# Later placement of the RWKV low-rank activations, and an earlier hand-over of the gate products in `rwkv_prepare`

A Trainium2 kernel in raw Bass, reviewed for correctness before it was run.

## The reference

~~~python
import math
import jax
import jax.numpy as jnp
from jax import lax
import numpy as np
D_MODEL = 1024
BATCH = 1
SEQ = 512
DEPTH = 2
N_MIXERS = 4
HEAD_DIM = 64
GROUP_WIDTH = D_MODEL // N_MIXERS
GROUP_HEADS = GROUP_WIDTH // HEAD_DIM
DIFF_DIM = HEAD_DIM // 2
ROPE_THETA = 10000.0
Q_BLOCK = 128
GDN_CHUNK = 64
CONV_K = 4
D_FF = ((8 * D_MODEL // 3 + 255) // 256) * 256
RWKV_DECAY_LORA = 64
RWKV_A_LORA = 64
RWKV_V_LORA = 32
RWKV_G_LORA = 160
N_MOD = 9
EPS = 1e-6
LNX_EPS = 64e-5
SPLIT_SIZES = (
    3 * GROUP_WIDTH,
    3 * GROUP_WIDTH,
    3 * GROUP_WIDTH,
    GROUP_HEADS, GROUP_HEADS, GROUP_WIDTH,
    GROUP_WIDTH, GROUP_WIDTH, GROUP_WIDTH,
    RWKV_DECAY_LORA, RWKV_A_LORA, RWKV_G_LORA,
)
RWKV_START = 9 * GROUP_WIDTH + 2 * GROUP_HEADS + GROUP_WIDTH
kernel_name = "hybrid_parallel_heads_diff_stick_gdn_rwkv7_macaron_adaln"
def rms_norm(x, gain, eps=EPS):
    xf = x.astype(jnp.float32)
    y = xf * lax.rsqrt(jnp.mean(xf * xf, axis=-1, keepdims=True) + eps)
    return (y * gain.astype(jnp.float32)).astype(x.dtype)
def l2_norm(x, eps=EPS):
    xf = x.astype(jnp.float32)
    return (xf * lax.rsqrt(jnp.sum(xf * xf, axis=-1, keepdims=True) + eps)).astype(x.dtype)
def modulate(h, gain, shift, scale):
    return rms_norm(h, gain) * (1 + scale) + shift
def swiglu(h, w13, w2):
    gate, up = jnp.split(h @ w13, 2, axis=-1)
    return (jax.nn.silu(gate) * up) @ w2
def split_cols(y, sizes):
    out, start = [], 0
    for s in sizes:
        out.append(y[..., start:start + s])
        start += s
    return out
def rope_tables(seq, dim):
    inv = ROPE_THETA ** (-jnp.arange(0, dim, 2, dtype=jnp.float32) / dim)
    ang = jnp.arange(seq, dtype=jnp.float32)[:, None] * inv[None, :]
    return jnp.cos(ang), jnp.sin(ang)
def apply_rope(x, cos, sin):
    extra = (1,) * (x.ndim - 3)
    cos = cos.reshape(cos.shape[:1] + extra + cos.shape[1:]).astype(x.dtype)
    sin = sin.reshape(sin.shape[:1] + extra + sin.shape[1:]).astype(x.dtype)
    x1, x2 = jnp.split(x, 2, axis=-1)
    return jnp.concatenate([x1 * cos - x2 * sin, x2 * cos + x1 * sin], axis=-1)
def token_shift_mix(y, mu):
    prev = jnp.pad(y, ((0, 0), (1, 0), (0, 0)))[:, :-1]
    return y + (prev - y) * mu
def causal_depthwise_conv(x, w):
    K, C = w.shape
    return lax.conv_general_dilated(
        x, w[:, None, :].astype(x.dtype), window_strides=(1,), padding=[(K - 1, 0)],
        dimension_numbers=("NWC", "WIO", "NWC"), feature_group_count=C)
def mixer_diff_attention(qkv, qk_g, lam_vec, subln_g, lambda_init, cos, sin):
    B_, S_ = qkv.shape[:2]
    q, k, v = jnp.split(qkv, 3, axis=-1)
    q = q.reshape(B_, S_, GROUP_HEADS, 2, DIFF_DIM)
    k = k.reshape(B_, S_, GROUP_HEADS, 2, DIFF_DIM)
    v = v.reshape(B_, S_, GROUP_HEADS, HEAD_DIM)
    q = apply_rope(rms_norm(q, qk_g[0]), cos, sin)
    k = apply_rope(rms_norm(k, qk_g[1]), cos, sin)
    lf = lam_vec.astype(jnp.float32)
    lam = jnp.exp(jnp.sum(lf[0] * lf[1])) - jnp.exp(jnp.sum(lf[2] * lf[3])) + lambda_init
    scale = DIFF_DIM ** -0.5
    outs = []
    for i in range(S_ // Q_BLOCK):
        q0, q1 = i * Q_BLOCK, (i + 1) * Q_BLOCK
        s = jnp.einsum("bqhcd,bkhcd->bhcqk", q[:, q0:q1], k[:, :q1]).astype(jnp.float32) * scale
        mask = jnp.arange(q1)[None, :] <= (q0 + jnp.arange(Q_BLOCK))[:, None]
        p = jax.nn.softmax(jnp.where(mask, s, -jnp.inf), axis=-1)
        w = p[:, :, 0] - lam * p[:, :, 1]
        outs.append(jnp.einsum("bhqk,bkhd->bqhd", w.astype(v.dtype), v[:, :q1]))
    o = jnp.concatenate(outs, axis=1)
    o = rms_norm(o, subln_g) * (1.0 - lambda_init)
    return o.reshape(B_, S_, GROUP_WIDTH)
def mixer_stick_breaking(qkv):
    B_, S_ = qkv.shape[:2]
    q, k, v = [t.reshape(B_, S_, GROUP_HEADS, HEAD_DIM) for t in jnp.split(qkv, 3, axis=-1)]
    scale = HEAD_DIM ** -0.5
    outs = []
    for i in range(S_ // Q_BLOCK):
        q0, q1 = i * Q_BLOCK, (i + 1) * Q_BLOCK
        z = jnp.einsum("bqhd,bkhd->bhqk", q[:, q0:q1], k[:, :q1]).astype(jnp.float32) * scale
        strict = jnp.arange(q1)[None, :] < (q0 + jnp.arange(Q_BLOCK))[:, None]
        log_keep = jnp.where(strict, jax.nn.log_sigmoid(-z), 0.0)
        between = lax.cumsum(log_keep, axis=3, reverse=True) - log_keep
        a = jnp.where(strict, jnp.exp(jax.nn.log_sigmoid(z) + between), 0.0)
        outs.append(jnp.einsum("bhqk,bkhd->bqhd", a.astype(v.dtype), v[:, :q1]))
    return jnp.concatenate(outs, axis=1).reshape(B_, S_, GROUP_WIDTH)
def gated_delta_rule(q, k, v, g, beta):
    B_, S_, H, Dk = k.shape
    Dv = v.shape[-1]
    C = GDN_CHUNK
    n = S_ // C
    def chunks(t):
        t = t.astype(jnp.float32).reshape((B_, n, C, H) + t.shape[3:])
        return jnp.moveaxis(t, 3, 1)
    q, k, v, beta = chunks(q), chunks(k), chunks(v), chunks(beta)
    g = jnp.cumsum(chunks(g), axis=-1)
    kb = k * beta[..., None]
    vb = v * beta[..., None]
    incl = jnp.tril(jnp.ones((C, C), bool))
    strict = jnp.tril(jnp.ones((C, C), bool), -1)
    diff = g[..., :, None] - g[..., None, :]
    decay = jnp.where(incl, jnp.exp(jnp.where(incl, diff, 0.0)), 0.0)
    A = jnp.where(strict, jnp.einsum("bhnid,bhnjd->bhnij", kb, k) * decay, 0.0)
    rhs = jnp.concatenate([vb, kb * jnp.exp(g)[..., None]], axis=-1)
    sol = lax.linalg.triangular_solve(A + jnp.eye(C, dtype=A.dtype), rhs, left_side=True,
                                      lower=True, unit_diagonal=True)
    u, w = sol[..., :Dv], sol[..., Dv:]
    qk = jnp.einsum("bhnid,bhnjd->bhnij", q, k) * decay
    q_dec = q * jnp.exp(g)[..., None]
    k_dec = k * jnp.exp(g[..., -1:] - g)[..., None]
    g_last = jnp.exp(g[..., -1])
    xs = (jnp.moveaxis(u, 2, 0), jnp.moveaxis(w, 2, 0), jnp.moveaxis(qk, 2, 0),
          jnp.moveaxis(q_dec, 2, 0), jnp.moveaxis(k_dec, 2, 0), jnp.moveaxis(g_last, 2, 0))
    def step(S, inp):
        u_i, w_i, qk_i, qd_i, kd_i, gl_i = inp
        v_new = u_i - jnp.einsum("bhck,bhkv->bhcv", w_i, S)
        o = jnp.einsum("bhck,bhkv->bhcv", qd_i, S) + jnp.einsum("bhij,bhjv->bhiv", qk_i, v_new)
        S = S * gl_i[..., None, None] + jnp.einsum("bhck,bhcv->bhkv", kd_i, v_new)
        return S, o
    S0 = jnp.zeros((B_, H, Dk, Dv), jnp.float32)
    _, o = lax.scan(step, S0, xs)
    return jnp.transpose(o, (1, 0, 3, 2, 4)).reshape(B_, S_, H, Dv)
def mixer_gated_deltanet(qkv, beta_raw, decay_raw, gate, conv_w, a_log, dt_bias, norm_g):
    B_, S_ = qkv.shape[:2]
    qkv = jax.nn.silu(causal_depthwise_conv(qkv, conv_w))
    q, k, v = [t.reshape(B_, S_, GROUP_HEADS, HEAD_DIM) for t in jnp.split(qkv, 3, axis=-1)]
    q = l2_norm(q) * (HEAD_DIM ** -0.5)
    k = l2_norm(k)
    beta = jax.nn.sigmoid(beta_raw.astype(jnp.float32))
    g = -jnp.exp(a_log.astype(jnp.float32)) * jax.nn.softplus(
        decay_raw.astype(jnp.float32) + dt_bias.astype(jnp.float32))
    o = gated_delta_rule(q, k, v, g, beta).astype(qkv.dtype)
    o = rms_norm(o, norm_g) * jax.nn.silu(gate.reshape(B_, S_, GROUP_HEADS, HEAD_DIM))
    return o.reshape(B_, S_, GROUP_WIDTH)
def wkv7(r, w, k, v, a, b):
    B_, S_, H, N = r.shape
    xs = tuple(jnp.moveaxis(t, 1, 0) for t in (r, w, k, v, a, b))
    def step(S, inp):
        r_t, w_t, k_t, v_t, a_t, b_t = inp
        sa = jnp.einsum("bhij,bhj->bhi", S, a_t)
        S = S * w_t[:, :, None, :] + sa[..., None] * b_t[..., None, :] + v_t[..., None] * k_t[..., None, :]
        return S, jnp.einsum("bhij,bhj->bhi", S, r_t)
    _, y = lax.scan(step, jnp.zeros((B_, H, N, N), jnp.float32), xs)
    return jnp.moveaxis(y, 0, 1)
def mixer_rwkv7(rcols, v_first, w0, w_up, a0, a_up, g_up, k_k, k_a, r_k, lnx_w, lnx_b,
                v0=None, vmix_up=None):
    r, k, v, wd, ad, gd = rcols[:6]
    B_, S_ = r.shape[:2]
    dtype = r.dtype
    f32 = jnp.float32
    w_log = -jax.nn.softplus(-(w0 + jnp.tanh(wd) @ w_up).astype(f32)) - 0.5
    decay = jnp.exp(-jnp.exp(w_log))
    a = jax.nn.sigmoid((a0 + ad @ a_up).astype(f32))
    g = (jax.nn.sigmoid(gd) @ g_up).astype(f32)
    if v_first is None:
        v_first = v
    else:
        v = v + (v_first - v) * jax.nn.sigmoid(v0 + rcols[6] @ vmix_up)
    def heads(t):
        return t.reshape(B_, S_, GROUP_HEADS, HEAD_DIM)
    kk = heads(l2_norm(heads(k * k_k)).astype(f32).reshape(B_, S_, GROUP_WIDTH))
    k = k.astype(f32) * (1 + (a - 1) * k_a.astype(f32))
    r_h, k_h, v_h, a_h = heads(r.astype(f32)), heads(k), heads(v.astype(f32)), heads(a)
    y = wkv7(r_h, heads(decay), k_h, v_h, -kk, kk * a_h)
    mean = jnp.mean(y, axis=-1, keepdims=True)
    var = jnp.mean(jnp.square(y - mean), axis=-1, keepdims=True)
    lnx_w_h = lnx_w.astype(f32).reshape(GROUP_HEADS, HEAD_DIM)
    lnx_b_h = lnx_b.astype(f32).reshape(GROUP_HEADS, HEAD_DIM)
    y = (y - mean) * lax.rsqrt(var + LNX_EPS) * lnx_w_h + lnx_b_h
    y = y + jnp.sum(r_h * k_h * r_k.astype(f32), axis=-1, keepdims=True) * v_h
    o = (y.reshape(B_, S_, GROUP_WIDTH) * g).astype(dtype)
    return o, v_first
def setup_inputs(seed: int = 0) -> dict:
    key = jax.random.key(seed)
    keys = jax.random.split(key, 64)
    counter = [0]
    def nk():
        counter[0] += 1
        return keys[counter[0] - 1]
    def nrm(shape, scale):
        return jax.random.normal(nk(), shape, jnp.float32) * scale
    def unif(shape, lo, hi):
        return jax.random.uniform(nk(), shape, jnp.float32, lo, hi)
    L, D, GW, H, F = DEPTH, D_MODEL, GROUP_WIDTH, GROUP_HEADS, D_FF
    P = sum(SPLIT_SIZES)
    P_RWKV = P - RWKV_START
    dt = jnp.exp(unif((L, H), math.log(1e-3), math.log(1e-1)))
    return {
        "x": nrm((BATCH, SEQ, D), 1.0),
        "c": nrm((BATCH, D), 1.0),
        "ada_w": nrm((L, D, N_MOD * D), 0.5 * D ** -0.5),
        "ada_b": nrm((L, N_MOD * D), 0.01),
        "norm_g": 1.0 + nrm((L, 3, D), 0.02),
        "ffn_w13": nrm((L, 2, D, 2 * F), D ** -0.5),
        "ffn_w2": nrm((L, 2, F, D), F ** -0.5),
        "w_in": nrm((L, D, P), D ** -0.5),
        "w_out": nrm((L, N_MIXERS * GW, D), (N_MIXERS * GW) ** -0.5),
        "diff_qk_g": 1.0 + nrm((L, 2, DIFF_DIM), 0.02),
        "diff_lambda": nrm((L, 4, DIFF_DIM), 0.1),
        "diff_subln_g": 1.0 + nrm((L, HEAD_DIM), 0.02),
        "gdn_conv_w": nrm((L, CONV_K, 3 * GW), CONV_K ** -0.5),
        "gdn_a_log": jnp.log(unif((L, H), 1.0, 16.0)),
        "gdn_dt_bias": dt + jnp.log(-jnp.expm1(-dt)),
        "gdn_norm_g": 1.0 + nrm((L, HEAD_DIM), 0.02),
        "rwkv_mu": unif((L, P_RWKV), 0.0, 1.0),
        "rwkv_w0": unif((L, GW), -6.0, 0.0),
        "rwkv_w_up": nrm((L, RWKV_DECAY_LORA, GW), 0.1),
        "rwkv_a0": nrm((L, GW), 0.1),
        "rwkv_a_up": nrm((L, RWKV_A_LORA, GW), 0.5 * RWKV_A_LORA ** -0.5),
        "rwkv_g_up": nrm((L, RWKV_G_LORA, GW), RWKV_G_LORA ** -0.5),
        "rwkv_k_k": 0.85 + nrm((L, GW), 0.05),
        "rwkv_k_a": 1.0 + nrm((L, GW), 0.05),
        "rwkv_r_k": nrm((L, H, HEAD_DIM), 0.1),
        "rwkv_lnx_w": 1.0 + nrm((L, GW), 0.05),
        "rwkv_lnx_b": nrm((L, GW), 0.01),
        "rwkv_vmix_down": nrm((L - 1, D, RWKV_V_LORA), D ** -0.5),
        "rwkv_vmix_mu": unif((L - 1, RWKV_V_LORA), 0.0, 1.0),
        "rwkv_v0": nrm((L - 1, GW), 0.1),
        "rwkv_vmix_up": nrm((L - 1, RWKV_V_LORA, GW), 0.5 * RWKV_V_LORA ** -0.5),
    }
def reference(x, c, ada_w, ada_b, norm_g, ffn_w13, ffn_w2, w_in, w_out, diff_qk_g,
              diff_lambda, diff_subln_g, gdn_conv_w, gdn_a_log, gdn_dt_bias, gdn_norm_g,
              rwkv_mu, rwkv_w0, rwkv_w_up, rwkv_a0, rwkv_a_up, rwkv_g_up, rwkv_k_k, rwkv_k_a,
              rwkv_r_k, rwkv_lnx_w, rwkv_lnx_b, rwkv_vmix_down, rwkv_vmix_mu, rwkv_v0,
              rwkv_vmix_up):
    B_, S_, D_ = x.shape
    cos, sin = rope_tables(S_, DIFF_DIM)
    cond = jax.nn.silu(c)
    h = x
    v_first = None
    for l in range(DEPTH):
        mod = (cond @ ada_w[l] + ada_b[l]).reshape(B_, N_MOD, 1, D_)
        sh1, sc1, g1, sh2, sc2, g2, sh3, sc3, g3 = [mod[:, i] for i in range(N_MOD)]
        hn = modulate(h, norm_g[l, 0], sh1, sc1)
        h = h + 0.5 * g1 * swiglu(hn, ffn_w13[l, 0], ffn_w2[l, 0])
        hn = modulate(h, norm_g[l, 1], sh2, sc2)
        if l == 0:
            w_in_l, sizes, mu = w_in[l], SPLIT_SIZES, rwkv_mu[l]
        else:
            w_in_l = jnp.concatenate([w_in[l], rwkv_vmix_down[l - 1]], axis=1)
            sizes = SPLIT_SIZES + (RWKV_V_LORA,)
            mu = jnp.concatenate([rwkv_mu[l], rwkv_vmix_mu[l - 1]])
        proj = hn @ w_in_l
        cols = split_cols(proj, sizes)
        lambda_init = 0.8 - 0.6 * math.exp(-0.3 * l)
        o_a = mixer_diff_attention(cols[0], diff_qk_g[l], diff_lambda[l], diff_subln_g[l],
                                   lambda_init, cos, sin)
        o_b = mixer_stick_breaking(cols[1])
        o_c = mixer_gated_deltanet(cols[2], cols[3], cols[4], cols[5], gdn_conv_w[l],
                                   gdn_a_log[l], gdn_dt_bias[l], gdn_norm_g[l])
        rcols = split_cols(token_shift_mix(proj[..., RWKV_START:], mu), sizes[6:])
        if l == 0:
            o_d, v_first = mixer_rwkv7(rcols, None, rwkv_w0[l], rwkv_w_up[l], rwkv_a0[l],
                                       rwkv_a_up[l], rwkv_g_up[l], rwkv_k_k[l], rwkv_k_a[l],
                                       rwkv_r_k[l], rwkv_lnx_w[l], rwkv_lnx_b[l])
        else:
            o_d, v_first = mixer_rwkv7(rcols, v_first, rwkv_w0[l], rwkv_w_up[l], rwkv_a0[l],
                                       rwkv_a_up[l], rwkv_g_up[l], rwkv_k_k[l], rwkv_k_a[l],
                                       rwkv_r_k[l], rwkv_lnx_w[l], rwkv_lnx_b[l],
                                       rwkv_v0[l - 1], rwkv_vmix_up[l - 1])
        mixed = jnp.concatenate([o_a, o_b, o_c, o_d.astype(o_a.dtype)], axis=-1)
        h = h + g2 * (mixed @ w_out[l])
        hn = modulate(h, norm_g[l, 2], sh3, sc3)
        h = h + 0.5 * g3 * swiglu(hn, ffn_w13[l, 1], ffn_w2[l, 1])
    return h
_drawn_inputs = setup_inputs
def setup_inputs(seed=0):
    import zlib
    import numpy as np
    out = dict(_drawn_inputs(seed))
    spreads = {}
    factors = {'ada_b': 3.947,
     'norm_g': 5.769,
     'diff_qk_g': 8.0,
     'diff_lambda': 3.213,
     'diff_subln_g': 200.0,
     'gdn_norm_g': 26.76,
     'rwkv_w_up': 6.228,
     'rwkv_a0': 8.0,
     'rwkv_k_k': 200.0,
     'rwkv_k_a': 6.003,
     'rwkv_lnx_w': 45.394,
     'rwkv_lnx_b': 200.0,
     'rwkv_vmix_down': 3.846,
     'rwkv_vmix_mu': 8.0,
     'rwkv_v0': 39.449,
     'rwkv_vmix_up': 3.851}
    for name, (base, spread) in spreads.items():
        noise = np.random.default_rng([zlib.crc32(name.encode()), seed]).standard_normal(out[name].shape)
        drawn = base * np.exp(spread * noise) if base else spread * noise
        out[name] = jnp.asarray(drawn.astype(out[name].dtype))
    for name, factor in factors.items():
        out[name] = (out[name] * factor).astype(out[name].dtype)
    return out
~~~

## The kernel before

This version passed the check below.

Parts that the change does not touch are left out, as marked.

~~~python
from contextlib import ExitStack
import math
import numpy as np
import concourse.bass as bass
from concourse import mybir
F32 = mybir.dt.float32
ALU = mybir.AluOpType
ACT = mybir.ActivationFunctionType
AX = mybir.AxisListType
D, S, L = 1024, 512, 2
P = 128
KT = D // P
F = ((8 * D // 3 + 255) // 256) * 256
FT = F // P
TT = S // P
C = 64
EPS, LNX_EPS = 1e-6, 64e-5
NEG = -1.0e30
SLOT, RING = 2048, 2
F32R = mybir.dt.float32r
FH = FT // 2
ADA = 9 * D // 256
ADA_FIRST = 2 * D // 256
X_HI = 44
PARAMS = {}
# ... lines 26 to 32 left out
NPARAM = _at
LORA = {"wa": 0, "g": 256, "gv": 512}
NLORA = 768
CONSTS = {}
# ... lines 37 to 44 left out
NCONST = _at
FREE = 30
DIFF_Q, DIFF_K, DIFF_V = 0, 2, 4
ST_Q, ST_K, ST_V = 6, 8, 10
GDN_IN, ROWS, GATE = 12, 18, 19
R_, K_, V_, WDAD, GD, GDVM = 21, 23, 25, 27, 28, 29
V_FIRST = 52
CONV, SHIFT = 30, 36
RB, GDIF, GG = 38, 39, 40
ROPE = 50
LORA_U = 50
GQ, GK = 0, 2
G_KBT, G_QDT, G_VBN, G_KBEG, G_KDN = 12, 14, 4, 6, 8
R_AT, R_BT, R_KT, R_RT, R_AN, R_BN, R_KN, R_VN = 10, 30, 32, 21, 34, 36, 38, 16
BONUS, R_GATE = 40, 42
NT, X_BD, XT_BD, NS = 44, 46, 48, 50
QT, AAK, QRK, U_, T_, DZ = 23, 25, 26, 27, 28, 29
W_BD, DM, DI, U0, WT, QT2, QRK2, ZZ, NS2 = 0, 2, 3, 4, 6, 8, 10, 11, 12
W_IN_UNITS = [(128 * i, 128) for i in range(18)] + [(2304, 8)] + [(2312 + 128 * i, 128) for i in range(10)] + [(3592, 64)]
# ... lines 64 to 104 left out
def rope():
    inv = (10000.0 ** (-np.arange(0, 32, 2, dtype=np.float32) / np.float32(32))).astype(np.float32)
    ang = np.arange(S, dtype=np.float32)[:, None] * inv[None, :]
    return np.stack([np.tile(np.cos(ang).T, (8, 1)), np.tile(np.sin(ang).T, (8, 1))], 1).astype(np.float32)
def trunk(nc, x_t, cond, params, lora, consts, rope_t, w_ada_start, w_ada_next, w_ada, w_13, w_2, w_proj, w_out, out_t):
    with ExitStack() as ctx:
# ... lines 111 to 146 left out
        ps = ctx.enter_context(nc.psum_tensor("ps", [P, 8, 512], F32))
        signals = {}
        def sem(name):
            for a, b in (("ffn1_", "ffn_"), ("ffn2_", "ffn_"), ("mix_", "proj_"), ("dq_", "r_")):
                name = name.replace(a, b)
            if name not in signals:
                signals[name] = ctx.enter_context(nc.semaphore(name))
# ... lines 154 to 261 left out
        START_GROUP = (0, 1, 2, 2, 3, 3, 4, 4)
# ... lines 263 to 351 left out
        def ffn(n, stage, ada):
# ... lines 353 to 358 left out
            with nc.Block(no_gpsimd_drain=True) as block:
# ... lines 360 to 367 left out
                def _(pe):
# ... lines 369 to 377 left out
                    for f in range(FT):
                        w = weights.take(pe, stage, f)
                        if f >= 2:
                            pe.wait_ge(sem(f"{stage}_mul"), f - 1)
                        for up in range(2):
                            mm = product(pe, bank(2 * (f % 2) + up),
                                         [(part(w, 2 * k + up), x_parts(k)) for k in range(KT)],
                                         f"{stage}_xlo" if f + up == 0 else None)
                        mm.then_inc(sem(f"{stage}_gate_up"), 1)
                        columns(f)
# ... lines 388 to 491 left out
        def projection():
            n_u = len(W_IN_UNITS)
            with nc.Block(no_gpsimd_drain=True) as block:
# ... lines 495 to 513 left out
                def _(act):
                    norm_act(act, 1, "proj")
                    for u in range(0, n_u, 2):
# ... lines 517 to 520 left out
                        if u == ROWS + 2:
                            act.wait_ge(sem("proj_copied_act"), ROWS // 2 + 1)
                            act.activation(rb, raw, ACT.Sigmoid).then_inc(sem("g_rows"), 1)
                        if u == ROWS + 4:
                            act.wait_ge(sem("g_x"), 1)
# ... lines 526 to 567 left out
        def diff_attention():
            SQ, RS, VN, PR, WTT = FREE, FREE + 4, FREE + 18, FREE + 10, FREE + 16
            DEPTH = 3
# ... lines 571 to 576 left out
            with nc.Block(no_gpsimd_drain=True) as block:
# ... lines 578 to 585 left out
                def _(pe):
# ... lines 587 to 593 left out
                            .then_inc(sem("dq_rot"), 1)
                    pe.wait_ge(sem("dq_rs"), 4)
                    for p in range(2):
                        for t in range(TT):
                            tr = pe.transpose(bank(p, t * 128, t * 128 + 128), unit(DIFF_V + p, t * 128, t * 128 + 128),
                                              const("ident"))
                        tr.then_inc(sem("dv_t"), 1)
                    pe.wait_ge(sem("dq_ready"), 1)
                    pe.wait_ge(sem("dv_nat"), 2)
                    def scores(i):
                        hh, q = divmod(i, TT)
                        n = (q + 1) * 128
                        if i >= DEPTH:
                            pe.wait_ge(sem("d_exp"), 2 * (i - DEPTH + 1))
                        for c in range(2):
                            b = 2 * (i % DEPTH) + c
                            pe.matmul(bank(b, 0, n), comp(DIFF_Q, hh, c, q * 128, q * 128 + 128),
                                      comp(DIFF_K, hh, c, 0, n), start=True, stop=False, skip_group_check=True)
                        for c in range(2):
                            b = 2 * (i % DEPTH) + c
                            mm = pe.matmul(bank(b, n - 128, n), const("ident"), const("causal_add"), start=False,
                                           stop=True, skip_group_check=True)
                        mm.then_inc(sem("d_scores"), 1)
                    def turn(i):
                        hh, q = divmod(i, TT)
                        pe.wait_ge(sem("d_w"), i + 1)
                        if i:
                            pe.wait_ge(sem("d_wtc"), i)
                        for b in range(q + 1):
                            tr = pe.transpose(bank(6, b * 128, b * 128 + 128),
                                              unit(PR + 2 * (i % DEPTH), b * 128, b * 128 + 128), const("ident"))
                        tr.then_inc(sem("d_wt"), 1)
                    def value(i):
                        hh, q = divmod(i, TT)
                        pe.wait_ge(sem("d_wtc"), i + 1)
                        if i == n_it // 2:
                            pe.wait_ge(sem("d_o"), 1)
                        for b in range(q + 1):
                            mm = pe.matmul(bank(7, q * 128, q * 128 + 128, 64 * (hh % 2), 64 * (hh % 2) + 64),
                                           v_nat[:, b, hh * 64:hh * 64 + 64], unit(WTT + i % 2, b * 128, b * 128 + 128),
                                           start=(b == 0), stop=(b == q))
                        mm.then_inc(sem("d_pv"), 1)
                    for i in range(n_it + 3):
                        if i < n_it:
                            scores(i)
                        if 2 <= i <= n_it + 1:
                            turn(i - 2)
                        if i >= 3:
                            value(i - 3)
                    for p in range(2):
                        pe.wait_ge(sem("d_o"), 2 * p + 2)
                        pe.matmul(bank(p), const("group64"), unit(SQ + p), start=True, stop=True)\
                            .then_inc(sem("do_ss"), 1)
                @block.scalar
                def _(act):
                    act.activation(unit(WDAD, 0, S, 0, 64), unit(WDAD, 0, S, 0, 64), ACT.Tanh)
                    act.activation(unit(GD), unit(GD), ACT.Sigmoid)
                    act.activation(unit(GDVM, 0, S, 0, 32), unit(GDVM, 0, S, 0, 32), ACT.Sigmoid)
                    for u in range(4):
                        act.wait_ge(sem("dq_ss"), u + 1)
                        act.activation(unit(RS + u), bank(u), ACT.Ln, bias=const("eps", 1), scale=1.0 / 32)\
                            .then_inc(sem("dq_ln"), 1)
                    for u in range(4):
                        act.wait_ge(sem("dq_ln"), u + 1)
                        act.activation(unit(RS + u), unit(RS + u), ACT.Exp, scale=-0.5).then_inc(sem("dq_rs"), 1)
                    for p in range(2):
                        act.wait_ge(sem("dv_t"), p + 1)
                        act.activation(v_nat[:, :, p * 128:p * 128 + 128],
                                       bank(p).rearrange("p (t d) -> p t d", t=TT), ACT.Copy).then_inc(sem("dv_nat"), 1)
                    for i in range(n_it + 2):
                        if i < n_it:
                            hh, q = divmod(i, TT)
                            n = (q + 1) * 128
                            act.wait_ge(sem("d_negmax"), i + 1)
                            if i >= DEPTH:
                                act.wait_ge(sem("d_wt"), i - DEPTH + 1)
                            for c in range(2):
                                s = 8 * (i % DEPTH) + c
                                act.activation(unit(PR + 2 * (i % DEPTH) + c, 0, n), bank(2 * (i % DEPTH) + c, 0, n), ACT.Exp,
                                               bias=st[:, s + 2:s + 3], scale=scale, accum_out=st[:, s + 4:s + 5])\
                                    .then_inc(sem("d_exp"), 1)
                        if i >= 2:
                            j = i - 2
                            n = (j % TT + 1) * 128
                            act.wait_ge(sem("d_wt"), j + 1)
                            if j >= 2:
                                act.wait_ge(sem("d_pv"), j - 1)
                            act.activation(unit(WTT + j % 2, 0, n), bank(6, 0, n), ACT.Copy)\
                                .then_inc(sem("d_wtc"), 1)
                    for p in range(2):
                        act.wait_ge(sem("do_ss"), p + 1)
                        act.activation(unit(RS + p), bank(p), ACT.Ln, bias=const("eps", 1), scale=1.0 / 64)\
                            .then_inc(sem("do_ln"), 1)
                    for p in range(2):
                        act.wait_ge(sem("do_ln"), p + 1)
                        act.activation(unit(RS + p), unit(RS + p), ACT.Exp, scale=-0.5).then_inc(sem("do_rs"), 1)
                @block.vector
                def _(dve):
                    for u in range(4):
                        dve.tensor_tensor(unit(SQ + u), unit(DIFF_Q + u), unit(DIFF_Q + u), ALU.mult)\
                            .then_inc(sem("dq_sq"), 1)
                    for u in range(4):
                        dve.wait_ge(sem("dq_rs"), u + 1)
                        dve.scalar_tensor_tensor(out=unit(DIFF_Q + u), in0=unit(DIFF_Q + u),
                                                 scalar=prm("q_g" if u < 2 else "k_g"), in1=unit(RS + u),
                                                 op0=ALU.mult, op1=ALU.mult).then_inc(sem("dq_scaled"), 1)
                    dve.wait_ge(sem("rope_in"), 16)
                    for u in range(4):
                        dve.wait_ge(sem("dq_rot"), u + 1)
                        dve.tensor_tensor(unit(SQ + u), bank(4 + u), unit(ROPE + 1), ALU.mult)
                        last = dve.tensor_tensor(unit(DIFF_Q + u), unit(DIFF_Q + u), unit(ROPE), ALU.mult)
                    last.then_inc(sem("dq_dve"), 1)
                    dve.wait_ge(sem("dq_dve"), 1)
# ... lines 707 to 742 left out
        def stick_breaking():
            TMP, LG, AW, VN = 0, FREE, FREE + 12, FREE + 18
            v_nat = units(VN, 2, TT, 256)
            NH = 4
            PLACE = {0: (0, 0), 1: (1, 0), 3: (1, 384), 2: (2, 0)}
            WIDTH = (512, 512, 256)
            N_U = len(WIDTH)
# ... lines 750 to 756 left out
                k, c = PLACE[j]
                return unit(u + N_U * (hh % 2) + k, c, c + S - 128 * j)
            with nc.Block(no_gpsimd_drain=True) as block:
                zero_previous(block, ["s_q", "sv_t", "sv_nat", "s_z", "s_sp", "s_l0", "s_l", "s_arg", "s_a",
                                      "s_pv"])
                @block.tensor
                def _(pe):
                    for p in range(2):
                        for t in range(TT):
                            tr = pe.transpose(bank(6 + p, t * 128, t * 128 + 128), unit(ST_V + p, t * 128, t * 128 + 128),
                                              const("ident"))
                        tr.then_inc(sem("sv_t"), 1)
                    pe.wait_ge(sem("s_q"), 1)
                    def out(hh, j, a=0, e=None):
                        k, c = PLACE[j]
                        return bank(N_U * (hh % 2) + k, c + a, c + (S - 128 * j if e is None else e))
                    def z(hh):
                        if hh >= 2:
                            pe.wait_ge(sem("s_a"), N_U * (hh - 1))
                        for k in range(N_U):
                            for j in (j for j in PLACE if PLACE[j][0] == k):
                                mm = pe.matmul(out(hh, j), rows(ST_K, hh, j * 128, j * 128 + 128),
                                               rows(ST_Q, hh, j * 128, S), start=(PLACE[j][1] == 0), stop=False,
                                               skip_group_check=True)
                            mm.then_inc(sem("s_z"), 1)
                    def arg(hh):
                        pe.wait_ge(sem("s_l"), hh + 1)
                        for k in range(N_U):
                            for j in (j for j in PLACE if PLACE[j][0] == k):
                                pe.matmul(out(hh, j), const("neg_tri"), tile(LG, hh, j),
                                          start=False, stop=False, skip_group_check=True)
                                for j2 in range(j + 1, TT):
                                    pe.matmul(out(hh, j, 128 * (j2 - j)), const("neg_ones"), tile(LG, hh, j2),
                                              start=False, stop=False, skip_group_check=True)
                                mm = pe.matmul(out(hh, j, 0, 128), const("ident"), const("strict_add"),
                                               start=False, stop=True, skip_group_check=True)
                            mm.then_inc(sem("s_arg"), 1)
                    def value(hh):
                        pe.wait_ge(sem("s_a"), N_U * (hh + 1))
                        if hh == 0:
                            pe.wait_ge(sem("sv_nat"), 2)
                        for j in range(TT):
                            mm = pe.matmul(bank(6 + hh // 2, 128 * j, S, 64 * (hh % 2), 64 * (hh % 2) + 64),
                                           v_nat[:, j, hh * 64:hh * 64 + 64], tile(AW, hh, j),
                                           start=(j == 0), stop=(j == TT - 1), skip_group_check=True)
                        mm.then_inc(sem("s_pv"), 1)
                    for i in range(NH + 2):
                        if i < NH:
                            z(i)
                        if 1 <= i <= NH:
                            arg(i - 1)
                        if i >= 2:
                            value(i - 2)
                @block.scalar
                def _(act):
                    for p in range(2):
                        act.wait_ge(sem("sv_t"), p + 1)
                        act.activation(v_nat[:, :, p * 128:p * 128 + 128],
                                       bank(6 + p).rearrange("p (t d) -> p t d", t=TT), ACT.Copy)\
                            .then_inc(sem("sv_nat"), 1)
                    for i in range(NH + 2):
                        if i >= 2:
                            hh = i - 2
                            if hh >= 2:
                                act.wait_ge(sem("s_pv"), hh - 1)
                            for k in range(N_U):
                                act.wait_ge(sem("s_arg"), N_U * hh + k + 1)
                                act.activation(whole(AW, hh, k), bank(N_U * (hh % 2) + k, 0, WIDTH[k]), ACT.Exp)\
                                    .then_inc(sem("s_a"), 1)
                        if i < NH:
                            if i >= 2:
                                act.wait_ge(sem("s_l0"), N_U * (i - 1))
                            for k in range(N_U):
                                act.wait_ge(sem("s_z"), N_U * i + k + 1)
                                act.activation(whole(TMP, i, k), bank(N_U * (i % 2) + k, 0, WIDTH[k]), ACT.Abs)\
                                    .then_inc(sem("s_sp"), 1)
                            for step in range(1, 3):
                                for k in range(N_U):
                                    act.wait_ge(sem("s_sp"), 3 * N_U * i + N_U * (step - 1) + k + 1)
                                    t = whole(TMP, i, k)
                                    if step == 1:
                                        ins = act.activation(t, t, ACT.Exp, scale=-1.0)
                                    else:
                                        ins = act.activation(t, t, ACT.Ln, bias=const("one", 1))
                                    ins.then_inc(sem("s_sp"), 1)
                @block.vector
                def _(dve):
                    dve.tensor_scalar(area[:, ST_Q:ST_Q + 2, :], area[:, ST_Q:ST_Q + 2, :], 64 ** -0.5, None, ALU.mult)\
                        .then_inc(sem("s_q"), 1)
                    for hh in range(NH):
                        if hh >= 2:
                            dve.wait_ge(sem("s_arg"), N_U * (hh - 1))
                        for k in range(N_U):
                            dve.wait_ge(sem("s_sp"), 3 * N_U * hh + 2 * N_U + k + 1)
                            dve.scalar_tensor_tensor(out=whole(LG, hh, k), in0=bank(N_U * (hh % 2) + k, 0, WIDTH[k]),
                                                     scalar=0.0, in1=whole(TMP, hh, k), op0=ALU.max, op1=ALU.add)\
                                .then_inc(sem("s_l0"), 1)
                        dve.wait_ge(sem("s_l0"), N_U * (hh + 1))
                        for j in range(TT):
                            first = tile(LG, hh, j)[:, 0:128]
                            last = dve.tensor_tensor(first, first, tri_keep, ALU.mult)
                        last.then_inc(sem("s_l"), 1)
                    for p in range(2):
                        dve.wait_ge(sem("s_pv"), 2 * p + 2)
                        dve.tensor_copy(xn[:, 2 + p, :], bank(6 + p))
        def gdn_prepare():
            SQ, RS, EG = FREE, FREE + 4, FREE + 10
            with nc.Block(no_gpsimd_drain=True) as block:
                zero_previous(block, ["g_sq", "g_ss", "g_ln", "g_rs",
                                      "g_bcast", "g_eg", "g_nat_t", "g_natc", "g_nate", "g_cb", "g_qk", "g_kv_t",
                                      "g_kv", "g_dve", "lora_in"])
# ... lines 868 to 906 left out
                    for u in range(4):
                        act.wait_ge(sem("g_ss"), u + 1)
                        act.activation(unit(RS + u), bank(u), ACT.Ln, bias=const("eps", 1)).then_inc(sem("g_ln"), 1)
                    for u in range(4):
                        act.wait_ge(sem("g_ln"), u + 1)
                        act.activation(unit(RS + u), unit(RS + u), ACT.Exp, scale=-0.5).then_inc(sem("g_rs"), 1)
                @block.vector
                def _(dve):
                    link = in_order(dve, sem("g_dve"))
                    for u in range(4):
                        dve.tensor_tensor(unit(SQ + u), unit(GDN_IN + u), unit(GDN_IN + u), ALU.mult)\
                            .then_inc(sem("g_sq"), 1)
                    dve.wait_ge(sem("g_nat_t"), 1)
                    dve.tensor_copy(nat[:, :, :, :].rearrange("p a t r -> p (a t r)"), bank(0, 0, 96))\
                        .then_inc(sem("g_natc"), 1)
                    dve.wait_ge(sem("g_nate"), 1)
                    link(dve.tensor_tensor(natc[:, :, :], natc[:, :, :], nat[:, 0, :, 0:4], ALU.mult))
                    link(dve.tensor_scalar(natc[:, :, :], natc[:, :, :], -1.0, None, ALU.mult))
                    for u in range(4):
                        dve.wait_ge(sem("g_rs"), u + 1)
                        dve.scalar_tensor_tensor(out=unit(u), in0=unit(GDN_IN + u), scalar=64 ** -0.5 if u < 2 else 1.0,
                                                 in1=unit(RS + u), op0=ALU.mult, op1=ALU.mult)\
                            .then_inc(sem("g_qk"), 1)
                    dve.wait_ge(sem("g_qk"), 4)
                    dve.wait_ge(sem("g_eg"), 2)
                    for p in range(2):
                        dve.tensor_tensor(unit(G_KBT + p), unit(GK + p), bank(4 + p), ALU.mult)
                        dve.tensor_tensor(unit(G_QDT + p), unit(GQ + p), unit(EG + p), ALU.mult)
                        dve.tensor_copy(egc[:, :, p], unit(EG + p).rearrange("p (c s) -> p c s", s=C)[:, :, C - 1])
                    vb, kb, kd = units(G_VBN, 2, TT, 256), units(G_KBEG, 2, TT, 256), units(G_KDN, 2, TT, 256)
                    for t in range(TT):
                        dve.wait_ge(sem("g_kv_t"), t + 1)
                        def heads(ap):
                            return ap.rearrange("p (h d) -> p h d", h=4)
                        dve.tensor_tensor(heads(vb[:, t, :]), heads(bank(t, 256, 512)), across(nat[:, 0, t, 0:4], C), ALU.mult)
                        dve.tensor_tensor(heads(kb[:, t, :]), heads(bank(t, 0, 256)), across(natc[:, t, :], C), ALU.mult)
                        dve.tensor_tensor(heads(kd[:, t, :]), heads(bank(t, 0, 256)), across(nat[:, 2, t, 4:8], C), ALU.mult)
        def rwkv_prepare():
            def up(name, a, r0=0, r1=P):
                at = LORA[name] + a
                return area[r0:r1, LORA_U:LORA_U + 2, :].rearrange("p u s -> p (u s)")[:, at:at + 128]
            with nc.Block(no_gpsimd_drain=True) as block:
                zero_previous(block, ["r_lora", "r_gates", "r_lw", "r_dve", "r_sq", "r_ss",
                                      "r_ln", "r_rs", "r_bsq", "r_bonus", "r_g", "r_e", "r_op", "r_nat_t",
                                      "r_nat", "r_d"])
                @block.tensor
                def _(pe):
                    for p in range(2):
                        a = 128 * p
                        pe.matmul(bank(p), up("wa", a, 0, 64), unit(WDAD, 0, S, 0, 64), start=True, stop=True)
                    for p in range(2):
                        a = 128 * p
                        pe.matmul(bank(2 + p), up("wa", a, 64, 128), unit(WDAD, 0, S, 64, 128), start=True, stop=True)
                    for p in range(2):
                        a = 128 * p
                        pe.matmul(bank(4 + p), up("g", a), unit(GD), start=True, stop=False)
                        pe.matmul(bank(4 + p), up("gv", a, 0, 32), unit(GDVM, 0, S, 0, 32), start=False, stop=True)
                    for p in range(2):
                        a = 128 * p
                        mm = pe.matmul(bank(6 + p), up("gv", a, 32, 64), unit(GDVM, 0, S, 32, 64), start=True, stop=True)
                    mm.then_inc(sem("r_lora"), 1)
                    pe.wait_ge(sem("r_gates"), 8)
                    pe.wait_ge(sem("r_sq"), 2)
                    for p in range(2):
                        pe.matmul(bank(p), const("group64"), unit(44 + p), start=True, stop=True).then_inc(sem("r_ss"), 1)
                    pe.wait_ge(sem("r_bsq"), 2)
                    for p in range(2):
                        pe.matmul(bank(2 + p), const("group64"), unit(48 + p), start=True, stop=True).then_inc(sem("r_bonus"), 1)
                    pe.wait_ge(sem("r_op"), 1)
                    for i, u in enumerate((R_AT, 38, 44, V_)):
                        for p in range(2):
                            b = 4 + (2 * i + p) % 4
                            if 2 * i + p >= 4:
                                pe.wait_ge(sem("r_nat"), 2 * i + p - 3)
                            for t in range(TT):
                                tr = pe.transpose(bank(b, t * 128, t * 128 + 128), unit(u + p, t * 128, t * 128 + 128),
                                                  const("ident"))
                            tr.then_inc(sem("r_nat_t"), 1)
                @block.scalar
                def _(act):
                    act.wait_ge(sem("r_lora"), 1)
                    for u, b, c in ((30, 0, "w0"), (32, 2, "a0"), (34, 6, "v0")):
                        for p in range(2):
                            act.activation(unit(u + p), bank(b + p), ACT.Sigmoid, bias=prm(c, p)).then_inc(sem("r_gates"), 1)
                    for p in range(2):
                        act.activation(unit(R_GATE + p), bank(4 + p), ACT.Copy).then_inc(sem("r_gates"), 1)
                    for p in range(2):
                        act.wait_ge(sem("r_ss"), p + 1)
                        act.activation(unit(44 + p), bank(p), ACT.Ln, bias=const("eps", 1)).then_inc(sem("r_ln"), 1)
                    for p in range(2):
                        act.wait_ge(sem("r_ln"), p + 1)
                        act.activation(unit(44 + p), unit(44 + p), ACT.Exp, scale=-0.5).then_inc(sem("r_rs"), 1)
                    act.wait_ge(sem("r_g"), 1)
                    two = lambda u: area[:, u:u + 2, :]
                    act.activation(two(30), two(30), ACT.Exp).then_inc(sem("r_e"), 1)
                    act.activation(two(46), two(34), ACT.Exp, scale=-1.0).then_inc(sem("r_e"), 1)
                    act.wait_ge(sem("r_bonus"), 2)
                    act.activation(two(48), two(34), ACT.Exp).then_inc(sem("r_e"), 1)
                    act.activation(two(50), two(50), ACT.Exp).then_inc(sem("r_e"), 1)
                    for i, u in enumerate((R_AN, R_BN, R_KN, R_VN)):
                        n4 = units(u, 2, TT, 256)
                        for p in range(2):
                            b = 4 + (2 * i + p) % 4
                            act.wait_ge(sem("r_nat_t"), 2 * i + p + 1)
                            act.activation(n4[:, :, p * 128:p * 128 + 128],
                                           bank(b).rearrange("p (t d) -> p t d", t=TT), ACT.Copy).then_inc(sem("r_nat"), 1)
                @block.vector
                def _(dve):
                    link = in_order(dve, sem("r_dve"))
                    two = lambda u: area[:, u:u + 2, :]
                    for p in range(2):
                        last = dve.tensor_scalar(unit(38 + p), unit(K_ + p), prm("k_k", p), None, ALU.mult)
                    link(last)
                    for p in range(2):
                        dve.tensor_tensor(unit(44 + p), unit(38 + p), unit(38 + p), ALU.mult).then_inc(sem("r_sq"), 1)
                    dve.wait_ge(sem("r_gates"), 6)
                    link(dve.tensor_tensor(two(36), two(V_), two(V_FIRST), ALU.subtract))
                    link(dve.scalar_tensor_tensor(out=two(V_FIRST), in0=two(36), scalar=prm("first"), in1=two(V_FIRST),
                                                  op0=ALU.mult, op1=ALU.add))
                    link(dve.tensor_tensor(two(36), two(V_FIRST), two(V_), ALU.subtract))
                    link(dve.tensor_tensor(two(36), two(36), two(34), ALU.mult))
                    link(dve.tensor_tensor(two(V_), two(V_), two(36), ALU.add))
                    for p in range(2):
                        last = dve.tensor_scalar(unit(46 + p), unit(32 + p), -1.0, prm("k_a", p), ALU.add, ALU.mult)
                    link(last)
                    link(dve.scalar_tensor_tensor(out=two(K_), in0=two(46), scalar=1.0, in1=two(K_), op0=ALU.add,
                                                  op1=ALU.mult))
                    for p in range(2):
                        dve.scalar_tensor_tensor(out=unit(48 + p), in0=unit(R_ + p), scalar=prm("r_k", p),
                                                 in1=unit(K_ + p), op0=ALU.mult, op1=ALU.mult).then_inc(sem("r_bsq"), 1)
                    link(dve.tensor_scalar(two(30), two(30), -math.exp(-0.5), None, ALU.mult))
                    for p in range(2):
                        last = dve.tensor_tensor_scan(unit(34 + p), const("reset", S), unit(30 + p), 0.0, ALU.mult, ALU.add)
                    link(last)
                    for p in range(2):
                        g3 = unit(34 + p).rearrange("p (c s) -> p c s", s=C)
                        dve.tensor_tensor(unit(30 + p), unit(34 + p), unit(30 + p), ALU.subtract)
                        last = dve.tensor_tensor(unit(50 + p).rearrange("p (c s) -> p c s", s=C),
                                                 across(g3[:, :, C - 1], C), g3, ALU.subtract)
                    last.then_inc(sem("r_g"), 1)
# ... lines 1047 to 1063 left out
        def delta_rules():
# ... lines 1065 to 1080 left out
            LEVELS = 6
# ... lines 1082 to 1087 left out
            def b8(b):
                return bank(b).rearrange("p (k w) -> p k w", w=64)
            def x_sum(t, s, g, transposed=False):
                first = 22 * t + 4 * s
                if s == 0:
                    return first + (1 if transposed else 3) + g
                return first + (1 + g if s == LEVELS - 1 else 1 + 2 * g + transposed)
            def x_prod(t, s, g, transposed=False):
                first = 18 * t + 4 * (s - 1)
                return first + (1 + g if s == LEVELS - 1 else 1 + 2 * g + transposed)
# ... lines 1098 to 1101 left out
            with nc.Block(no_gpsimd_drain=True) as block:
# ... lines 1103 to 1107 left out
                def _(pe):
# ... lines 1109 to 1199 left out
                    def scan_y(c):
# ... lines 1201 to 1206 left out
                        for mp in range(4):
                            mixer, pair = divmod(mp, 2)
                            pe.matmul(bank(5, mp * 64, mp * 64 + 64), state[:, mp, :],
                                      unit((R_RT if mixer else G_QDT) + pair, 64 * c, 64 * c + 64),
                                      start=True, stop=False, skip_group_check=True)
                            for par_ in range(2):
                                hh = 2 * pair + par_
                                o = bank(5, mp * 64, mp * 64 + 64, 64 * par_, 64 * par_ + 64)
                                mm = pe.matmul(o, uu[:, 4 * mixer + hh, :], qt[:, matrix(mixer, hh), r0:r1],
                                               start=False, stop=not mixer, skip_group_check=True)
                                if mixer:
                                    mm = pe.matmul(o, vn[:, t, hh * 64:hh * 64 + 64], qrk[:, 2 * par_ + pair, r0:r1],
                                                   start=False, stop=True, skip_group_check=True)
                        mm.then_inc(sem("c_y"), 1)
                        for mp in range(4):
                            mixer, pair = divmod(mp, 2)
                            for par_ in range(2):
# ... lines 1224 to 1228 left out
                                if mixer:
                                    mm = pe.matmul(o, kn[r0:r1, t, hh * 64:hh * 64 + 64],
                                                   vn[r0:r1, t, hh * 64:hh * 64 + 64], start=False, stop=True,
                                                   skip_group_check=True)
                        mm.then_inc(sem("c_t"), 1)
# ... lines 1234 to 1296 left out
                def _(dve):
# ... lines 1298 to 1342 left out
                    for t in range(TT):
# ... lines 1344 to 1349 left out
                        for s in range(LEVELS):
# ... lines 1351 to 1366 left out
                            for g in range(2):
                                last = s == LEVELS - 1
                                for xt in ((True,) if last else (False, True)):
                                    dve.wait_ge(sem("c_xp"), x_prod(t, s, g, xt and not last))
                                    a = bd4(xt_bd if xt else x_bd, g)
# ... lines 1372 to 1377 left out
        def mix_out():
            SQ, RS = 30, 34
# ... lines 1380 to 1468 left out
        with nc.Fori(0, L) as layer:
# ... lines 1470 to 1496 left out
            mix_out()
            ffn(2, "ffn2", False)
            with nc.Block(no_gpsimd_drain=True) as block:
                zero_previous(block, [])
# ... lines 1501 to 1509 left out
def pack(inputs):
# ... lines 1511 to 1535 left out
    for layer in range(L):
# ... lines 1537 to 1552 left out
        put("subln", np.tile(f["diff_subln_g"][layer], 2)[:, None])
        put("gdn_g", np.tile(f["gdn_norm_g"][layer], 2)[:, None])
        put("q_g", np.tile(f["diff_qk_g"][layer, 0], 4)[:, None])
        put("k_g", np.tile(f["diff_qk_g"][layer, 1], 4)[:, None])
# ... lines 1557 to 1571 left out
def kernel(**inputs):
    import concourse.bacc as bacc
    from concourse.bass_utils import run_bass_kernel_spmd
    nc = bacc.Bacc("TRN2", target_bir_lowering=False, num_devices=1)
    arrays = pack(inputs)
    args = [nc.dram_tensor(n, a.shape, F32, kind="ExternalInput").ap() for n, a in arrays.items()]
    out = nc.dram_tensor("out_t", (P, KT, S), F32, kind="ExternalOutput").ap()
# ... lines 1579 to 1583 left out
~~~

## The change

The Tanh and two Sigmoid activations on the RWKV low-rank rows move from the start of `diff_attention` to the start of `stick_breaking`, so that the ScalarEngine reaches the attention norm sooner. In `rwkv_prepare` the products for w0, a0 and v0 are issued first and signalled with `r_lora` 1, and the output-gate products follow with `r_lora` 2. The ScalarEngine can then start its six sigmoids while the TensorEngine still works on the gate. The wait for the two gate copies moves to just before the transposes that use banks 4 and 5 again.

~~~diff
--- before.py
+++ after.py
@@ -645,11 +645,8 @@
                         pe.matmul(bank(p), const("group64"), unit(SQ + p), start=True, stop=True)\
                             .then_inc(sem("do_ss"), 1)
                 @block.scalar
                 def _(act):
-                    act.activation(unit(WDAD, 0, S, 0, 64), unit(WDAD, 0, S, 0, 64), ACT.Tanh)
-                    act.activation(unit(GD), unit(GD), ACT.Sigmoid)
-                    act.activation(unit(GDVM, 0, S, 0, 32), unit(GDVM, 0, S, 0, 32), ACT.Sigmoid)
                     for u in range(4):
                         act.wait_ge(sem("dq_ss"), u + 1)
                         act.activation(unit(RS + u), bank(u), ACT.Ln, bias=const("eps", 1), scale=1.0 / 32)\
                             .then_inc(sem("dq_ln"), 1)
@@ -808,8 +805,11 @@
                         if i >= 2:
                             value(i - 2)
                 @block.scalar
                 def _(act):
+                    act.activation(unit(WDAD, 0, S, 0, 64), unit(WDAD, 0, S, 0, 64), ACT.Tanh)
+                    act.activation(unit(GD), unit(GD), ACT.Sigmoid)
+                    act.activation(unit(GDVM, 0, S, 0, 32), unit(GDVM, 0, S, 0, 32), ACT.Sigmoid)
                     for p in range(2):
                         act.wait_ge(sem("sv_t"), p + 1)
                         act.activation(v_nat[:, :, p * 128:p * 128 + 128],
                                        bank(6 + p).rearrange("p (t d) -> p t d", t=TT), ACT.Copy)\
@@ -958,22 +958,24 @@
                         a = 128 * p
                         pe.matmul(bank(2 + p), up("wa", a, 64, 128), unit(WDAD, 0, S, 64, 128), start=True, stop=True)
                     for p in range(2):
                         a = 128 * p
-                        pe.matmul(bank(4 + p), up("g", a), unit(GD), start=True, stop=False)
-                        pe.matmul(bank(4 + p), up("gv", a, 0, 32), unit(GDVM, 0, S, 0, 32), start=False, stop=True)
-                    for p in range(2):
-                        a = 128 * p
                         mm = pe.matmul(bank(6 + p), up("gv", a, 32, 64), unit(GDVM, 0, S, 32, 64), start=True, stop=True)
                     mm.then_inc(sem("r_lora"), 1)
-                    pe.wait_ge(sem("r_gates"), 8)
+                    for p in range(2):
+                        a = 128 * p
+                        pe.matmul(bank(4 + p), up("g", a), unit(GD), start=True, stop=False)
+                        mm = pe.matmul(bank(4 + p), up("gv", a, 0, 32), unit(GDVM, 0, S, 0, 32), start=False, stop=True)
+                    mm.then_inc(sem("r_lora"), 1)
+                    pe.wait_ge(sem("r_gates"), 6)
                     pe.wait_ge(sem("r_sq"), 2)
                     for p in range(2):
                         pe.matmul(bank(p), const("group64"), unit(44 + p), start=True, stop=True).then_inc(sem("r_ss"), 1)
                     pe.wait_ge(sem("r_bsq"), 2)
                     for p in range(2):
                         pe.matmul(bank(2 + p), const("group64"), unit(48 + p), start=True, stop=True).then_inc(sem("r_bonus"), 1)
                     pe.wait_ge(sem("r_op"), 1)
+                    pe.wait_ge(sem("r_gates"), 8)
                     for i, u in enumerate((R_AT, 38, 44, V_)):
                         for p in range(2):
                             b = 4 + (2 * i + p) % 4
                             if 2 * i + p >= 4:
@@ -987,8 +989,9 @@
                     act.wait_ge(sem("r_lora"), 1)
                     for u, b, c in ((30, 0, "w0"), (32, 2, "a0"), (34, 6, "v0")):
                         for p in range(2):
                             act.activation(unit(u + p), bank(b + p), ACT.Sigmoid, bias=prm(c, p)).then_inc(sem("r_gates"), 1)
+                    act.wait_ge(sem("r_lora"), 2)
                     for p in range(2):
                         act.activation(unit(R_GATE + p), bank(4 + p), ACT.Copy).then_inc(sem("r_gates"), 1)
                     for p in range(2):
                         act.wait_ge(sem("r_ss"), p + 1)
~~~

## The check

The check is the build for the chip, then a run in the instruction-level simulator with its race detector on. The run must end, and the outputs must be finite and agree with the reference within bounds. The ways it can end:

A. it passes
B. a data race: two accesses to the same memory (SBUF, PSUM or DRAM) that nothing orders, a PSUM bank conflict among them
C. a semaphore race: a wait that different increments can meet, or an increment or clear that is not ordered with a wait and can change what the wait sees
D. deadlock or hang: instructions wait on each other for ever, whether the build finds the cycle, the simulator stops, or the run times out
E. NaN or inf turns up in an output or on the way
F. wrong values: finite, but they differ from the reference by more than the check allows
G. a read of memory that was never written or still holds another tile's data, or an access out of bounds
H. the build refuses the kernel: no space, an operand or instruction that the hardware rules do not allow, or a check of the builder such as low-precision accumulation
I. the chip stops the program with an error

## The review, before the run

**Moved activations.** They rewrite units 27 (`WDAD`), 28 (`GD`) and 29 (`GDVM`) in place. In `stick_breaking`, `LG` covers units 30–35, `AW` 42–47 and `VN` 48–49, and the stick inputs are 6–11. In the shown code of `diff_attention`, the scratch starts at 30. The shown readers of 27–29 are the matmuls of `rwkv_prepare`, a later block. The old place had no wait either, so the block boundary already ordered these units. Safe.

**Semaphore counts.**
- `r_lora`: the TensorEngine is the only incrementer shown. It gives 1 after banks 0–3, 6 and 7, and 2 after banks 4 and 5. The ScalarEngine waits for 1, then for 2.
- `r_gates`: six Sigmoids, then two Copies, make 8. The TensorEngine waits for 6 and later 8; the VectorEngine waits for 6.
- No name is new, so the `zero_previous` list still covers them.
- No cycle: both `r_lora` increments come before any TensorEngine wait in this block, and the first six gates need only `r_lora` 1.

**PSUM.**
- Banks 0 and 1 are rewritten for `r_ss` after `r_gates` 6, so their Sigmoids are done. The same wait covers banks 2 and 3 for `r_bonus`.
- Banks 4 and 5 are copied after `r_lora` 2. The transposes write them only after `pe.wait_ge(sem("r_gates"), 8)`. Banks 6 and 7 were read by gates 5 and 6.
- While the gate products fill banks 4 and 5, the ScalarEngine reads only banks 0–3, 6 and 7. No bank collision.
- Each gate product keeps its `start=True` then `start=False` pair in its own bank.

**SBUF operands of the gate products.** This place deserves the least trust. `up("g", a)` and `up("gv", a, 0, 32)` read the low-rank weights at `LORA_U = 50`. Flattened over units 50 and 51, `g` is columns 256–511, the upper half of unit 50. `gv` starts at 512, so it is columns 0–255 of unit 51.

The VectorEngine uses the same units as scratch in the same block:
`last = dve.tensor_tensor(unit(50 + p).rearrange("p (c s) -> p c s", s=C), across(g3[:, :, C - 1], C), g3, ALU.subtract)`.
It writes all 512 columns of unit 50 and then of unit 51, over both weights.

The only cross-engine wait of the VectorEngine ahead of that write is `dve.wait_ge(sem("r_gates"), 6)`. The other waits come from `link` on its own `r_dve`.

- Before: gate 6 followed `r_lora` 1, which sat on the last of all the low-rank matmuls. Gate 6 therefore proved that the weights had been read.
- After: gate 6 still follows `r_lora` 1, but that now sits on the bank 7 matmul, ahead of the four gate matmuls. Nothing the VectorEngine waits for says that those four have read units 50 and 51.

`r_lora` 2 and `r_gates` 7–8 would prove it, but only the ScalarEngine and TensorEngine wait for them. The engines have separate instruction streams that meet only through semaphores (the Trainium skill, "Trainium Architecture — The Big Picture"). TensorEngine reads and VectorEngine writes of these bytes are therefore unordered.

In time the write comes late: more than ten VectorEngine instructions, several over 1024 fp32 columns, stand between the wait and the write. The gate matmuls have very probably ended by then and the values would be right. That is only timing, and a detector that follows semaphore order should report it.

**Other overwrites.** The ScalarEngine's Exp on `two(50)` comes after its own `r_lora` 2 wait and after `r_g`. No shown instruction of this block writes units 28 and 29. Unit 44 is squared before `r_sq` and overwritten after `r_ss`, as before.

**Numerics, shapes, build.** The operands and functions are the same ones, in another order. No new tile or allocation appears.

Chances: A 0.12, B 0.82, C 0.01, D 0.01, E 0.01, F 0.02, G 0.01, H 0.00, I 0.00.
Forecast: B

## The result

The version failed with a data race.

~~~text
RaceCondition: Single-core race (core 0)
WRITE(area_56) without proper synchronization with prior op READ(area_56) which is PE instruction #2693, but this WRITE is only synchronized with PE instructions through #2692.
Prior Instruction I-5812 :  PE Matmult out=[dt.float32@ps_set+2048:[[4096, 128], [1, 512]]] in=[dt.float32@area_56_set+14336:[[27648, 128], [1, 512]], dt.float32@area_56_set+25856:[[27648, 128], [1, 128]]] start_tensor_calc=True stop_tensor_calc=False tile_size=(128, 128) tile_position=(0, 0) 
Current Instruction I-5934 : DVE TensorTensor out=[dt.float32@area_56_set+25600:[[27648, 128], [1, 512]]] in=[dt.float32@area_56_set+17471:[[27648, 128], [64, 8], [0, 64]], dt.float32@area_56_set+17408:[[27648, 128], [1, 512]]] op=AluOpType.subtract 
~~~

## The repair

A later version passed the same check. Against the failing version:

~~~diff
--- before.py
+++ after.py
@@ -1035,18 +1035,19 @@
                     link(dve.scalar_tensor_tensor(out=two(K_), in0=two(46), scalar=1.0, in1=two(K_), op0=ALU.add,
                                                   op1=ALU.mult))
                     for p in range(2):
                         dve.scalar_tensor_tensor(out=unit(48 + p), in0=unit(R_ + p), scalar=prm("r_k", p),
                                                  in1=unit(K_ + p), op0=ALU.mult, op1=ALU.mult).then_inc(sem("r_bsq"), 1)
                     link(dve.tensor_scalar(two(30), two(30), -math.exp(-0.5), None, ALU.mult))
                     for p in range(2):
                         last = dve.tensor_tensor_scan(unit(34 + p), const("reset", S), unit(30 + p), 0.0, ALU.mult, ALU.add)
                     link(last)
+                    dve.wait_ge(sem("r_lora"), 2)
                     for p in range(2):
                         g3 = unit(34 + p).rearrange("p (c s) -> p c s", s=C)
                         dve.tensor_tensor(unit(30 + p), unit(34 + p), unit(30 + p), ALU.subtract)
                         last = dve.tensor_tensor(unit(50 + p).rearrange("p (c s) -> p c s", s=C),
                                                  across(g3[:, :, C - 1], C), g3, ALU.subtract)
                     last.then_inc(sem("r_g"), 1)
                     dve.wait_ge(sem("r_bonus"), 2)
                     for p in range(2):
                         dve.tensor_tensor(unit(BONUS + p), bank(2 + p), unit(V_ + p), ALU.mult)
~~~

## Why

**The fault.** In `rwkv_prepare`, units 50 and 51 (`LORA_U = 50`) first hold the low-rank weights. They later serve as scratch for the decay difference. The TensorEngine reads the weights and the VectorEngine overwrites them in the same block.

Before the change, `r_lora` was raised once, on the last of all the low-rank matmuls. The sigmoids waited for it, and the sixth sigmoid brought `r_gates` to 6. The VectorEngine's `dve.wait_ge(sem("r_gates"), 6)` therefore also proved that every weight had been read. No printed line states this.

The change puts the first increment of `r_lora` on the bank 7 product and issues the four gate matmuls after it. The six sigmoids now need only `r_lora` 1. The VectorEngine still waits for `r_gates` 6, but that chain now ends one instruction short of the first gate matmul.

**The message, in numbers.** The offsets count elements, and a unit is 512 elements.

- Prior read, inputs: 14336 = 28 × 512, which is `GD`. 25856 = 25600 + 256, which is unit 50, column 256, where `LORA["g"]` starts, with `a` = 0.
- Prior read, output: 2048 = 4 × 512, which is bank 4. With `stop_tensor_calc=False`, this is `pe.matmul(bank(4 + p), up("g", a), unit(GD), start=True, stop=False)` at `p` = 0.
- Current write, output: 25600 = 50 × 512, all 512 elements of unit 50.
- Current write, inputs: 17408 = 34 × 512, and 17471 = 17408 + 63, which is `g3[:, :, C - 1]`. This is the subtract into `unit(50 + p)` at `p` = 0.

The write covers elements 25600–26111 of each partition, and the weight read covers 25856–25983. The message says that the write is ordered only through PE #2692, while the read is #2693. In code order, the matmul just before the named one is the bank 7 product, which carries the first `r_lora` increment. That agrees.

By the same reading, the other `g` matmul is unordered against this write, and the two `up("gv", a, 0, 32)` matmuls against the write of unit 51. The one report printed does not show them.

**The repair.** One line is added: `dve.wait_ge(sem("r_lora"), 2)`, ahead of the loop that writes `unit(50 + p)`. The second `r_lora` increment sits on the last gate matmul. Matmuls complete in program order (the Trainium skill, "TensorE: Matmul & The Clock Gate"), so 2 means that all four reads are done.

This is a real cure: the write can no longer start before the reads. The earlier hand-over to the sigmoids stays. The wait cannot close a cycle in this block, because the TensorEngine has no wait in front of that increment there.

The wait also stands before `dve.tensor_tensor(unit(30 + p), ...)`, which did not need it. Waiting for `r_gates` 8 on the VectorEngine should order the write as well, since both copies follow `r_lora` 2 (not run).

**Not involved.** The repair leaves the three activations in `stick_breaking`, and it leaves `pe.wait_ge(sem("r_gates"), 8)` in its later place. The repaired version passed with both, so neither caused this failure.

**Not settled.** The trip of `nc.Fori(0, L)` in which the report arose is not shown. Neither is whether the failing version's values would have been right.

## On a chip

Nothing but timing would protect a chip: if the VectorEngine's write landed first, the gate products would use scratch in place of weights and give wrong values without an error. The code makes that unlikely, because no wait stands between the bank 7 product and the four gate matmuls, while the write comes behind six sigmoids of about 0.7 µs each and more than ten VectorEngine instructions. This rests on the code and on the ACTIVATE timing in the Trainium skill's "ScalarE: Activation LUTs"; no chip run is shown.

## The review in hindsight

The review named the fault, the pair of accesses and the letter. The deciding step was to ask what the unchanged wait `dve.wait_ge(sem("r_gates"), 6)` had proved before the change and what it still proved after it: "gate 6 still follows `r_lora` 1, but that now sits on the bank 7 matmul, ahead of the four gate matmuls." The message's "only synchronized with PE instructions through #2692" says the same.

The review got there by working out where the `g` and `gv` weights lie in units 50 and 51 and then looking for other writers of those units. It also kept likely timing apart from order: it expected right values and still forecast a report.

One detail is loose. "Unit 44 is squared before `r_sq`" should say that unit 38 is squared into unit 44. The conclusion drawn there is unaffected.

## What to carry to other kernels

When a semaphore increment moves to an earlier instruction, list every wait that depends on it, also through a second engine, and ask which reads and writes each wait used to cover. Here the VectorEngine's wait on `r_gates` did not change, yet it lost the four gate matmuls because `r_lora` 1 moved ahead of them. Check the input operands of the work that now comes after the signal as well as its PSUM outputs: the banks were guarded again, while the weights in reused SBUF scratch were not.
